# A change to a kernel

A Trainium2 kernel in raw Bass. Each change is traced through the code before it is run; then its result is given, and at the end why.

## The inputs

From the reference program:

~~~python
D_MODEL = 1024
BATCH = 1
SEQ = 512
DEPTH = 1
ROPE_THETA = 500000.0
NORM_EPS = 1e-6
BLOCK_Q = 128
MLA_HEADS = 8
MLA_NOPE_DIM = 64
MLA_ROPE_DIM = 32
MLA_QK_DIM = MLA_NOPE_DIM + MLA_ROPE_DIM
MLA_V_DIM = 64
MLA_Q_RANK = 384
MLA_KV_RANK = 256
MLA_WIDTH = MLA_HEADS * MLA_V_DIM
DIFF_HEADS = 4
DIFF_HEAD_DIM = 64
DIFF_V_DIM = 2 * DIFF_HEAD_DIM
DIFF_ROT_DIM = DIFF_HEAD_DIM // 4
DIFF_QK_WIDTH = DIFF_HEADS * 2 * DIFF_HEAD_DIM
DIFF_WIDTH = DIFF_HEADS * DIFF_V_DIM
N_BRANCHES = 2
IN_SIZES = (MLA_Q_RANK, MLA_KV_RANK, MLA_ROPE_DIM, DIFF_QK_WIDTH, DIFF_QK_WIDTH, DIFF_WIDTH, N_BRANCHES * D_MODEL)
IN_WIDTH = MLA_Q_RANK + MLA_KV_RANK + MLA_ROPE_DIM + 2 * DIFF_QK_WIDTH + DIFF_WIDTH + N_BRANCHES * D_MODEL
FFN_HIDDEN = ((-(-8 * D_MODEL // 3) + 255) // 256) * 256
CHUNK = 64
Q_BLOCK = 128
HEAD_DIM = 64
FOX_HEADS = 8
DSA_HEADS = 8
IDX_HEADS = 8
IDX_DIM = 32
TOPK_MAX = 256
ROPE_FRACTION = 4
D_FF = 2816
N_SUBLAYERS = 3
FOX_WIDTH = FOX_HEADS * HEAD_DIM
def setup_inputs(seed=0):
    out = dict(first_inputs(seed))
    for name, value in second_inputs(seed + 1).items():
        if name != "x":
            out[name + "_2"] = value
    return out
def setup_inputs(seed=0):
    import zlib
    import numpy as np
    out = dict(_drawn_inputs(seed))
    spreads = {}
    factors = {'norm_mix_g': 3.104,
     'b_gate': 3.25,
     'mla_q_norm_g': 8.0,
     'mla_kv_norm_g': 8.0,
     'diff_lambda_k1': 8.0,
     'diff_lambda_q2': 8.0,
     'diff_subln_g': 6.659,
     'norm_ffn_g': 4.01,
     'norm_final_g': 2.887,
     'ada_b_2': 3.695,
     'norm_g_2': 4.34,
     'fox_f_bias_2': 64.0,
     'fox_qk_g_2': 8.0,
     'dsa_qk_g_2': 8.0}
    for name, (base, spread) in spreads.items():
        noise = np.random.default_rng([zlib.crc32(name.encode()), seed]).standard_normal(out[name].shape)
        drawn = base * np.exp(spread * noise) if base else spread * noise
        out[name] = jnp.asarray(drawn.astype(out[name].dtype))
    for name, factor in factors.items():
        out[name] = (out[name] * factor).astype(out[name].dtype)
    return out
~~~

## The kernel

This version passes the check below. Parts that the changes do not touch are left out, as marked.

~~~python
from contextlib import ExitStack
import numpy as np
import concourse.bass as bass
from concourse import mybir
F32 = mybir.dt.float32
F32R = mybir.dt.float32r
I32 = mybir.dt.int32
BF16 = mybir.dt.bfloat16
ALU = mybir.AluOpType
ACT = mybir.ActivationFunctionType
AX = mybir.AxisListType.X
P = 128
S = 512
D = 1024
DT = D // P
FF = 2816
FT = FF // P
NB = S // P
EPS = 1e-6
# ... lines 20 to 27 left out
COLS = {}
# ... lines 29 to 33 left out
    COLS[_name] = (_at, _n)
    _at += _n
NCOLS = _at
SQUARES = ("ident", "ones", "halves", "rot_a", "rot_p", "rot_i", "rot_m", "causal", "chunked")
NSQ = len(SQUARES)
# ... lines 39 to 50 left out
def build(nc, wst, ada, xT, cols_d, squares_d, pos1_d, pos2_d, lams_d, out):
    ctx = ExitStack()
    with ctx:
        used_sems = {}
        def sem(name):
            if name not in used_sems:
                used_sems[name] = ctx.enter_context(nc.semaphore(name))
            return used_sems[name]
        region = ctx.enter_context(nc.sbuf_tensor("region", [P, 207 * KB // 4], F32))
        base = 0
        if nc.sbuf_base - 207 * KB > 0:
            base = nc.sbuf_base - 207 * KB
# ... lines 63 to 69 stand in the diff
        XH, XL = at("XH", 16, [P, DT, S], F32R), at("XL", 32, [P, DT, S], F32R)
        RAW = [at(f"RAW{j}", 48 + 4 * j, [P, 1024]) for j in range(3)]
        HI = [at(f"HI{j}", 60 + 4 * j, [P, 1024], F32R) for j in range(3)]
        LO = [at(f"LO{j}", 72 + 4 * j, [P, 1024], F32R) for j in range(3)]
        ADA = [at(f"ADA{j}", 84 + 4 * j, [P, 1024]) for j in range(2)]
        ACC = at("ACC", 92, [P, 1024])
        RB = at("RB", 96, [P, 2, S])
        SQ = at("SQ", 100, [P, 2, S])
        Y = at("Y", 104, [P, 2, S])
        T = at("T", 108, [P, 2, S])
        SQC = at("SQC", 112, [P, NSQ, P])
        CO = at("CO", 116.5, [P, NCOLS])
        MOD = at("MOD", 117.25, [P, 9 * DT])
        SM = at("SM", 117.625, [P, 96])
        IDENT_B, CAUSAL_B = at("IDENT_B", 206, [P, P], BF16), at("CAUSAL_B", 206.25, [P, P], BF16)
        SM2 = at("SM2", 206.5, [P, 48])
        A0 = 118
# ... lines 87 to 101 left out
        VM = at("VM", A0 + 28, [P, NB, S])
        KM = [at("KM0", A0 + 80, [P, 4, S]), at("KM1", A0, [P, 4, S])]
# ... lines 104 to 109 stand in the diff
        IQ, IK, DK2 = at("IQ", A0 + 48, [P, 2, S]), at("IK", A0 + 52, [P, S]), at("DK2", A0 + 54, [P, S])
        DVW = at("DVW", A0 + 56, [P, NB, 72])
# ... lines 112 to 130 left out
        SQV = {n: SQC[:, k, :] for k, n in enumerate(SQUARES)}
        def col(name, k=0, n=1, rows=slice(0, P)):
            a = COLS[name][0] + k
            return CO[rows, a:a + n]
        NMX, NBI, RSU, RIN = (SM[:, 4 * k:4 * k + 4] for k in range(4))
        LAM = SM[:, 16:24]
        SSD = SM[:, 24:40]
        RSD = SM[:, 40:56]
        M8 = SM[:, 56:64]
        GM = SM[:, 64:72]
        HG = SM[:, 72:80]
        PIH = SM[:, 80:81]
        EPSC = SM[:, 81:82]
        CND = SM[:, 88:96]
        FOXQ_G, DSAQ_G = SM[:, 82:83], SM[:, 83:84]
# ... lines 146 to 154 stand in the diff
        SPLIT_TB = np.cumsum([0] + [n[0] if n[4] is not None else 0 for n in NORMS]).tolist()
        def repeat(eng, times, body):
# ... lines 157 to 192 left out
        XA = {"out1": 0, "down1": DT, "down2": 2 * DT, "out2": 3 * DT, "down3": 4 * DT}
        OUT_T = [(OD, OTH1, OTL1, 4, 1), (OM, OTH1, OTL1, 0, 0), (OF, OTH2, OTL2, 0, 2), (OS, OTH2, OTL2, 4, 3)]
# ... lines 195 to 204 stand in the diff
                for j in range(3):
                    sp.wait_ge(sem("lo_ready"), 3 * i + j + 1)
                    sp.dma_start(RAW[j][:], wst[3 * i + (j + 3)]).then_inc(sem(f"raw{j}"), 16)
            repeat(sp, (NCH - 3) // 3, more)
            for n in range(3 + (NCH - 3) // 3 * 3, NCH):
                sp.wait_ge(sem("lo_ready"), n - 2)
                sp.dma_start(RAW[n % 3][:], wst[n]).then_inc(sem(f"raw{n % 3}"), 16)
            for t in range(DT):
                sp.wait_ge(sem("x_added"), XA["down3"] + t + 1)
                sp.dma_start(out[:, t, :], X[:, t, :]).then_inc(sem("stored"), 16)
            sp.wait_ge(sem("stored"), 16 * DT)
# ... lines 216 to 222 stand in the diff
                for j in range(2):
                    pool.wait_ge(sem("ada_added"), 2 * i + j + 1)
                    pool.dma_start(ADA[j][:], ada[2 * i + (j + 2)]).then_inc(sem(f"ada{j}"), 16)
            pool.wait_ge(sem("rotated"), 1)
            pool.wait_ge(sem("split_lo"), SPLIT_TB[3])
# ... lines 228 to 232 left out
            pool.dma_start(POS2[:].bitcast(I32), pos2_d.partition_broadcast(P)).then_inc(sem("pos_loaded"), 16)
# ... lines 234 to 238 left out
            def link(ins):
                pool_steps[0] += 1
                ins.then_inc(sem("f_link"), 1)
                pool.wait_ge(sem("f_link"), pool_steps[0])
# ... lines 243 to 250 left out
            for k, s in ((2, 1.0), (3, -1.0)):
                pool.tensor_scalar(FW[0:8, k, :], FW[0:8, a, :], s, None, ALU.mult).then_inc(sem("f_scaled"), 1)
# ... lines 253 to 256 left out
        def _(pe):
            mm = nc.tensor.matmul
# ... lines 259 to 264 left out
            def split_product(bank, w, blocks, tiles, moving, first=True, last=True, between={}):
                hi, lo = HI[w][:], LO[w][:]
# ... lines 267 to 280 left out
            def keep_warm(n):
                for _ in range(n):
                    mm(PS[:, 5, :], SQV["ident"], SQC[:, 0:4, :].rearrange("p n m -> p (n m)"), start=True,
                       stop=True)
            def norm(k):
                keep_warm(WARM[k][0])
# ... lines 287 to 305 stand in the diff
                if k:
                    pe.wait_ge(sem("normed"), NTB[k])
                for b in range(NB):
                    tok = slice(b * P, (b + 1) * P)
                    ins = nc.tensor.transpose(PS[:, 6, tok], RB[:, 1, tok], SQV["ident"])
                ins.then_inc(sem("rstd"), 1)
            def behind(k, n0, banks):
                ws = [chunk(n0 + g, 0, 0) for g in range(2)]
                for t in range(DT):
                    pe.wait_ge(sem("split_lo"), SPLIT_TB[k] + t + 1)
                    for g in range(2):
                        ins = split_product(PS[:, banks[g], :], ws[g], (t,), (t,), (XH, XL), first=t == 0,
                                            last=t == DT - 1)
                        if t == DT - 1:
                            used(ins)
            def rotate(q, src, perm, bank):
                mm(PS[:, bank, :], SQV[perm], src, start=True, stop=True).then_inc(sem("rot_mm"), 1)
# ... lines 323 to 348 left out
            def project_in2():
# ... lines 350 to 352 left out
                def spread(k):
# ... lines 354 to 357 left out
                    for b in range(NB):
                        tok = slice(b * P, (b + 1) * P)
                        ins = nc.tensor.transpose(PS[:, 4, tok], RB[:, q % 2, tok], SQV["ident"])
# ... lines 361 to 389 left out
                for j in range(IN2_STEPS):
# ... lines 391 to 399 left out
                        amid[4] = lambda: rotation(turning[0])
                    if j >= DOTS_FROM:
# ... lines 402 to 408 stand in the diff
                    if j == len(IN2):
                        pe.wait_ge(sem("in_copied"), e0 + len(IN2))
                        pe.wait_ge(sem("rot_read"), ROT_BASE["in2"] + len(ROT2))
                    if j >= len(IN2):
                        used(value_rows(j - len(IN2), w, amid))
                        continue
                    if j >= 3:
                        pe.wait_ge(sem("in_copied"), e0 + j - 2)
                    used(split_product(PS[:, j % 3, :], w, range(8), range(8), (XH, XL), between=amid))
# ... lines 418 to 474 left out
            def attention(a):
                at_ = ATT[a]
                n0 = FIRST["gates2"] + DT * (a - 2)
                def gate_blocks(u, part):
# ... lines 479 to 485 left out
                    ins = split_product(PS[:, 7, :], (n0 + u // 4) % 3, (b,), (b,), (XH, XL),
                                        first=b == 0, last=b == 7)
# ... lines 488 to 523 left out
            def turn(a):
                src, _, _, _, g = OUT_T[a]
# ... lines 526 to 566 left out
            def ffn(f, k):
                all_released()
                n0 = FIRST[f"up{f + 1}"]
                def three(i, tiles=3):
                    for j in range(tiles):
                        if not (isinstance(i, int) and i == 0):
                            pe.wait_ge(sem("hid"), 3 * i + (FT * f + j - 2))
                        if isinstance(i, int) and i == 0 and j == 0:
                            behind(k, n0, (0, 1))
                            continue
                        for g in range(2):
                            w = chunk(n0 + 2 * j + g, 6, i)
                            if f == 0 and j == 2 and g == 1 and tiles == 3:
                                ada_sum_loop(i)
                            used(split_product(PS[:, 2 * j + g, :], w, range(8), range(8), (XH, XL)))
                def ada_sum_loop(i):
                    pe.wait_ge(sem("ada_added"), 8 * i + 24)
                    pe.wait_ge(sem("mod"), i + 2)
                    for t in range(8):
                        ins = mm(PS[:, 7, t:t + 1], ACC[:, t * P:(t + 1) * P], SQV["ones"][:, 0:1],
                                 start=True, stop=True)
                    ins.then_inc(sem("ada_summed"), 1)
                three(0)
                with pe.Fori(1, 7) as i:
                    three(i)
                three(7, tiles=1)
                pe.wait_ge(sem("hid"), FT * f + FT - 2)
                released["hid"] += FT
                n0 = FIRST[f"down{f + 1}"]
                def two(i):
                    for j in range(2):
                        if not (isinstance(i, int) and i == 0):
                            pe.wait_ge(sem("x_added"), 2 * i + (XA[f"down{f + 1}"] + j - 1))
                        for g, blocks in enumerate(LAST_DOWN):
                            w = chunk(n0 + 3 * j + g, 6, i)
                            if isinstance(i, int) and i == 0 and j == 0:
                                pe.wait_ge(sem("hid_lo"), FT * f + 8 * g + blocks)
                            used(split_product(PS[:, 2 + j, :], w, range(blocks), range(8 * g, 8 * g + blocks),
                                               (HIDH, HIDL), first=g == 0, last=g == 2))
                two(0)
# ... lines 607 to 613 stand in the diff
            all_released()
            pe.wait_ge(sem("rotated"), len(ROT1))
            attention(0)
            pe.wait_ge(sem("onorm"), NU)
            pe.wait_ge(sem("split_lo"), SPLIT_TB[3])
# ... lines 619 to 641 left out
            out_proj(0, MH1, ML1)
            norm(3)
# ... lines 644 to 652 stand in the diff
            pe.wait_ge(sem("hnormed"), len(NRM2))
            pe.wait_ge(sem("dots_read"), NDOTS)
# ... lines 655 to 661 left out
            turn(3)
            pe.wait_ge(sem("turned_lo"), 16)
# ... lines 664 to 671 stand in the diff
            def split_hi(n0, step=0, i=0):
                n0 += 2
                if isinstance(i, int):
                    n0, step, i = n0 + step * i, 0, 0
                    if n0 >= NCH:
                        return
                if step == 0:
                    act.wait_ge(sem(f"raw{n0 % 3}"), 16 * (n0 // 3 + 1))
                    if n0 >= 3:
                        act.wait_ge(sem("chunk_used"), n0 - 2)
                else:
                    act.wait_ge(sem(f"raw{n0 % 3}"), (16 * step // 3) * i + 16 * (n0 // 3 + 1))
                    act.wait_ge(sem("chunk_used"), step * i + (n0 - 2))
                A(HI[n0 % 3][:], RAW[n0 % 3][:], ACT.Copy).then_inc(sem("hi_ready"), 1)
            def square(k, t, i=0):
                src = NORMS[k][1]
                if isinstance(i, int):
                    t, i = t + 2 * i, 0
                    if t >= 2:
                        act.wait_ge(sem("sum_added"), SAB[k] + t - 1)
                    elif k:
                        act.wait_ge(sem("sq_summed"), k)
# ... lines 694 to 700 stand in the diff
                g, oh = NORMS[k][3:5]
                act.wait_ge(sem("normed"), NTB[k] + t + 1)
                if isinstance(g, str):
                    A(oh[:, t, :], Y[:, t % 2, :], ACT.Copy).then_inc(sem("split_hi"), 1)
                else:
                    shift = 3 * g * DT + t
                    A(oh[:, t, :], Y[:, t % 2, :], ACT.Identity, bias=MOD[:, shift:shift + 1])\
                        .then_inc(sem("split_hi"), 1)
# ... lines 709 to 722 stand in the diff
                act.wait_ge(sem("angle"), k + 1)
                A(tab[:, 1, :], Y[:, 0, :], ACT.Sin).then_inc(sem("sin"), 1)
                A(Y[:, 1, :], Y[:, 0, :], ACT.Abs).then_inc(sem("absolute"), 1)
                act.wait_ge(sem("absolute"), k + 1)
                A(tab[:, 0, :], Y[:, 1, :], ACT.Sin, bias=PIH, scale=-1.0).then_inc(sem("table"), 1)
            def token_copies(n0, nchunks, dest, width):
                for j in range(nchunks):
                    split_hi(n0 + j)
                act.wait_ge(sem("chunk_used"), n0 + nchunks)
                for b in range(NB):
                    A(dest[:, b, :], PS[:, b, 0:width], ACT.Copy).then_inc(sem("v_copied"), 1)
# ... lines 734 to 754 left out
            def project_in2():
                n0 = FIRST["in2"]
                for j in range(IN2_STEPS):
# ... lines 758 to 765 left out
                    if j == FORGET_AT:
                        act.wait_ge(sem("f_z"), 1)
                        A(FW[0:8, 1, :], FW[0:8, 0, :], ACT.Abs).then_inc(sem("f_act"), 1)
                        act.wait_ge(sem("f_act"), 1)
                        A(FW[0:8, 2, :], FW[0:8, 1, :], ACT.Exp, scale=-1.0).then_inc(sem("f_act"), 1)
                        act.wait_ge(sem("f_act"), 2)
                        A(FW[0:8, 3, :], FW[0:8, 2, :], ACT.Ln, bias=1.0).then_inc(sem("f_act"), 1)
# ... lines 773 to 810 left out
            def attention(a):
                at_ = ATT[a]
                n0 = FIRST["gates2"] + DT * (a - 2)
                for u in range(NU + 2):
# ... lines 815 to 821 left out
                    if u >= 2:
# ... lines 823 to 827 left out
                        A(at_["PT"][v % 2][:, 0:n], PS[:, 3 + v % 2, 0:n], ACT.Copy).then_inc(sem("pt_copied"), 1)
# ... lines 829 to 841 left out
            def turn(a):
                src, oh, ol, f0, g = OUT_T[a]
                for f in range(4):
                    k = 4 * g + f
                    act.wait_ge(sem("turned"), k + 1)
                    A(oh[:, f0 + f, :], PS[:, 6 + k % 2, :], ACT.Copy,
                      scale=GM[:, 0:1] if a == 0 else 1.0).then_inc(sem("turned_hi"), 1)
            def merge(b):
                n0 = FIRST[f"merge{b + 1}"]
                def pair(i):
                    for j in range(2):
                        for g in range(2):
                            split_hi(n0 + 3 * j + g, 6, i)
                            act.wait_ge(sem("chunk_used"), 6 * i + (n0 + 3 * j + g + 1))
                            if b == 0:
                                bias = CO[:, bass.ds(COLS["b_gate"][0] + DT * g + j + 2 * i, 1)]
                            else:
                                bias = 0.0
                            if not (isinstance(i, int) and 8 * b + 2 * i + j == 0):
                                act.wait_ge(sem("merged"), 2 * i + (DT * b + j))
                            A(T[:, g, :], PS[:, 4 * j + g, :], ACT.Sigmoid, bias=bias).then_inc(sem("gate"), 1)
                        if isinstance(i, int) and j == 0:
                            turn(1)
                            turn(0)
                        split_hi(n0 + 3 * j + 2, 6, i)
                        act.wait_ge(sem("merged"), 2 * i + (8 * b + j + 1))
                        A((MH1, MH2)[b][:, bass.ds(2 * i + j, 1), :], Y[:, j:j + 1, :], ACT.Copy)\
                            .then_inc(sem("merged_hi"), 1)
                pair(0)
# ... lines 871 to 877 stand in the diff
                        act.wait_ge(sem("x_added"), XA[f"out{b + 1}"] + m)
                        square(k, m - 1)
                act.wait_ge(sem("x_added"), XA[f"out{b + 1}"] + DT)
                norm(k, first=DT - 1)
            def ffn(f):
                n0 = FIRST[f"up{f + 1}"]
                def three(i, tiles=3):
                    for j in range(tiles):
                        split_hi(n0 + 2 * j, 6, i)
                        if not (isinstance(i, int) and i == 0 and j == 0):
                            hidden(3 * i + (j - 1))
                        act.wait_ge(sem("chunk_used"), 6 * i + (n0 + 2 * j + 1))
                        A(SILU[j], PS[:, 2 * j, :], ACT.Silu).then_inc(sem("silu"), 1)
                        split_hi(n0 + 2 * j + 1, 6, i)
                def hidden(t):
                    act.wait_ge(sem("hid"), t + (FT * f + 1))
                    A(HIDH[:, bass.ds(t, 1), :], Y[:, 0:1, :], ACT.Copy).then_inc(sem("hid_hi"), 1)
                three(0)
                with act.Fori(1, 7) as i:
                    three(i)
                three(7, tiles=1)
                hidden(FT - 1)
                n0 = FIRST[f"down{f + 1}"]
                def two(i):
                    for j in range(2):
                        for g in range(3):
# ... lines 904 to 910 stand in the diff
                    table(3, TAB_I2)
                with act.Fori(1, 3) as i:
                    two(i)
# ... lines 914 to 931 stand in the diff
                split_hi(FIRST["uq"] + j)
                act.wait_ge(sem("chunk_used"), FIRST["uq"] + j + 1)
                for r in range(2):
                    m = 2 * j + r
                    if m < 4:
                        A(QM[0:64, 2 * m, :], PS[0:64, m, :], ACT.Copy, scale=MLA_SCALE).then_inc(sem("half_copied"), 1)
                        A(QM[0:64, 2 * m + 1, :], PS[64:128, m, :], ACT.Copy, scale=MLA_SCALE).then_inc(sem("proj_copied"), 1)
                    else:
                        A(Y[:, m - 4, :], PS[:, m, :], ACT.Copy, scale=MLA_SCALE).then_inc(sem("proj_copied"), 1)
            split_hi(FIRST["uk"])
            act.wait_ge(sem("chunk_used"), FIRST["uk"] + 1)
            for m in range(4):
                for r in range(2):
                    h = 2 * m + r
                    A(KM[h // 4][0:64, h % 4, :], PS[64 * r:64 * r + 64, m, :], ACT.Copy)\
# ... lines 947 to 950 left out
            A(RSD, SSD, ACT.Sqrt, bias=EPSC, scale=1.0 / P).then_inc(sem("diff_std"), 1)
            act.wait_ge(sem("g_sub_scaled"), 1)
# ... lines 953 to 959 stand in the diff
            attention(3)
# ... lines 961 to 964 left out
            ffn(2)
        @block.vector
        def _(v):
            V = nc.vector
            def split_lo(n0, step=0, i=0):
                n0 += 2
                if isinstance(i, int):
                    n0, step, i = n0 + step * i, 0, 0
                    if n0 >= NCH:
                        return
# ... lines 975 to 981 stand in the diff
            def add_square(k, t, i=0):
                if isinstance(i, int):
                    t, i = t + 2 * i, 0
                    if t:
                        v.wait_ge(sem("sum_added"), SAB[k] + t)
                else:
                    v.wait_ge(sem("sum_added"), 2 * i + (SAB[k] + t))
# ... lines 989 to 994 stand in the diff
                    v.wait_ge(sem("rstd"), k)
                V.tensor_copy(RB[:, 1, :].rearrange("p (b n) -> p b n", b=NB),
                              NR.unsqueeze(2).to_broadcast([P, NB, P])).then_inc(sem("expanded"), 1)
            def norm(k):
# ... lines 999 to 1022 stand in the diff
                if s > 0:
                    v.wait_ge(sem("split_hi"), s)
# ... lines 1025 to 1030 stand in the diff
                V.scalar_tensor_tensor(out=Y[:, t % 2, :], in0=src[:, t, :], scalar=scale, in1=PS[:, 6, :],
                                       op0=ALU.mult, op1=ALU.mult).then_inc(sem("normed"), 1)
            def lo(k, t):
                g, oh, ol = NORMS[k][3:]
                v.wait_ge(sem("split_hi"), SPLIT_TB[k] + t + 1)
                if not isinstance(g, str):
                    shift = 3 * g * DT + t
                    V.scalar_tensor_tensor(out=ol[:, t, :], in0=Y[:, t % 2, :], scalar=MOD[:, shift:shift + 1],
                                           in1=oh[:, t, :].bitcast(F32), op0=ALU.add, op1=ALU.subtract)\
                        .then_inc(sem("split_lo"), 1)
                    return
                V.tensor_tensor(ol[:, t, :], Y[:, t % 2, :], oh[:, t, :].bitcast(F32), ALU.subtract)\
                    .then_inc(sem("split_lo"), 1)
            steps = [0]
            def link(ins):
                steps[0] += 1
                ins.then_inc(sem("dve_link"), 1)
                v.wait_ge(sem("dve_link"), steps[0])
# ... lines 1049 to 1053 left out
            def angles(k, pos, freq):
                if k % 2:
                    v.wait_ge(sem("table"), k)
                link(V.tensor_scalar(Y[:, 1, :], pos, col(freq), None, ALU.mult))
                link(V.tensor_scalar(RB[:, 1, :], Y[:, 1, :], 1.0 / two_pi, MAGIC, ALU.mult, ALU.add))
                link(V.tensor_scalar(RB[:, 1, :], RB[:, 1, :], -MAGIC, None, ALU.add))
                for c in (C1, C2, C3):
                    link(V.scalar_tensor_tensor(out=Y[:, 1, :], in0=RB[:, 1, :], scalar=-c, in1=Y[:, 1, :],
                                                op0=ALU.mult, op1=ALU.add))
                V.tensor_scalar(Y[:, 0, :], Y[:, 1, :], 3.1415925, -3.1415925, ALU.min, ALU.max)\
                    .then_inc(sem("angle"), 1)
            def ada_piece(a0, step=0, i=0):
# ... lines 1066 to 1078 left out
                if kt == 0:
                    V.tensor_scalar(ACC[:], ADA[j][:], CND[:, 0:1], None, ALU.mult).then_inc(sem("ada_added"), 1)
# ... lines 1081 to 1092 left out
            def rope(q, bank, dst, tab, rows=slice(0, P), signal="rotated"):
                v.wait_ge(sem("rot_mm"), q + 1)
                ins = V.tensor_tensor(T[rows, 0, :], PS[rows, bank, :], tab[rows, 1, :], ALU.mult)
# ... lines 1096 to 1125 left out
                        v.wait_ge(sem("rstd"), k + 1)
                        scaled(k, j - first)
                        lo(k, j - first)
            def head_norm(k):
# ... lines 1130 to 1133 left out
                if t[0] in ("foxq", "foxk"):
                    dst = QF if t[0] == "foxq" else KF
                    g = FOXQ_G if t[0] == "foxq" else col("fox_g", 1)
                    for r in range(2):
                        rows = slice(64 * r, 64 * r + 64)
                        ins = V.scalar_tensor_tensor(
                            out=dst[0:64, 2 * t[1] + r, :], in0=R[rows, k % 4, :], scalar=g[rows, :],
                            in1=roots[rows, :], op0=ALU.mult, op1=ALU.mult)
                elif t[0] == "dsaq":
                    ins = V.scalar_tensor_tensor(out=t[1], in0=R[:, k % 4, :], scalar=DSAQ_G,
                                                 in1=roots, op0=ALU.mult, op1=ALU.mult)
                else:
                    ins = V.scalar_tensor_tensor(out=MISC[0:64, :], in0=MISC[0:64, :],
# ... lines 1147 to 1231 left out
            def attention(a):
                at_ = ATT[a]
                for u in range(NU + 3):
# ... lines 1235 to 1246 left out
                    if u >= 3:
# ... lines 1248 to 1256 left out
                        if a == 0:
                            dst = OD[:, i, (h // 2) * P:(h // 2 + 1) * P]
                            if h % 2:
                                ins = V.scalar_tensor_tensor(out=dst, in0=o, scalar=r, in1=dst, op0=ALU.mult,
# ... lines 1261 to 1267 left out
            def turn(a):
                src, oh, ol, f0, g = OUT_T[a]
                for f in range(4):
                    k = 4 * g + f
                    v.wait_ge(sem("turned_hi"), k + 1)
                    if a == 0:
                        ins = V.scalar_tensor_tensor(out=ol[:, f0 + f, :], in0=PS[:, 6 + k % 2, :], scalar=GM[:, 0:1],
                                                     in1=oh[:, f0 + f, :].bitcast(F32), op0=ALU.mult,
                                                     op1=ALU.subtract)
                    else:
                        ins = V.tensor_tensor(ol[:, f0 + f, :], PS[:, 6 + k % 2, :],
# ... lines 1279 to 1288 left out
            def merge(b):
                n0 = FIRST[f"merge{b + 1}"]
                mh, ml = ((MH1, ML1), (MH2, ML2))[b]
                def pair(i):
                    for j in range(2):
# ... lines 1294 to 1308 left out
                        V.tensor_tensor(Y[:, j, :], T[:, 0, :], T[:, 1, :], ALU.add).then_inc(sem("merged"), 1)
# ... lines 1310 to 1316 left out
            def merge_piece(i, j):
                kt = 2 * i + j
                if isinstance(i, int):
# ... lines 1320 to 1322 left out
                v.wait_ge(sem("ada_added"), kt)
                V.scalar_tensor_tensor(out=ACC[:], in0=ADA[j][:], scalar=CND[:, bass.ds(kt, 1)], in1=ACC[:],
# ... lines 1325 to 1331 stand in the diff
                for m in range(DT):
                    split_lo(n0 + m)
# ... lines 1334 to 1336 left out
                    if b == 0:
                        V.tensor_tensor(X[:, m, :], X[:, m, :], PS[:, m % 4, :], ALU.add)\
# ... lines 1339 to 1349 left out
            def ffn(f):
                n0 = FIRST[f"up{f + 1}"]
                def three(i, tiles=3):
                    for j in range(tiles):
# ... lines 1354 to 1356 left out
                        split_lo(n0 + 2 * j, 6, i)
# ... lines 1358 to 1360 left out
                        if earlier:
                            low(3 * i + (j - 1))
# ... lines 1363 to 1368 stand in the diff
                            ada_take(i + 2, loop=True)
                def multiply(i, j):
                    v.wait_ge(sem("chunk_used"), 6 * i + (n0 + 2 * j + 2))
                    v.wait_ge(sem("silu"), 3 * i + (FT * f + j + 1))
                    if not (isinstance(i, int) and FT * f + 3 * i + j == 0):
                        v.wait_ge(sem("hid_lo"), 3 * i + (FT * f + j))
                    V.tensor_tensor(Y[:, 0, :], SILU[j % 3], PS[:, 2 * (j % 3) + 1, :], ALU.mult)\
                        .then_inc(sem("hid"), 1)
                def low(t):
                    v.wait_ge(sem("hid_hi"), t + (FT * f + 1))
                    V.tensor_tensor(HIDL[:, bass.ds(t, 1), :], Y[:, 0:1, :], HIDH[:, bass.ds(t, 1), :].bitcast(F32),
                                    ALU.subtract).then_inc(sem("hid_lo"), 1)
# ... lines 1381 to 1385 left out
                low(FT - 1)
# ... lines 1387 to 1389 left out
                if f == 1:
                    v.wait_ge(sem("pos_loaded"), 32)
                    link(V.tensor_copy(POS2[:], POS2[:].bitcast(I32)))
# ... lines 1393 to 1399 stand in the diff
                            split_lo(n0 + 3 * j + g, 6, i)
                        v.wait_ge(sem("chunk_used"), 6 * i + (n0 + 3 * j + 3))
                        bank = PS[:, 2 + j:3 + j, :]
                        xt = X[:, bass.ds(2 * i + j, 1), :]
                        gate = (0, 2, 8)[f] * DT
                        if f == 0:
                            V.tensor_tensor(xt, xt, bank, ALU.add).then_inc(sem("x_added"), 1)
                        else:
                            V.scalar_tensor_tensor(out=xt, in0=bank,
# ... lines 1409 to 1415 stand in the diff
                with v.Fori(1, 3) as i:
# ... lines 1417 to 1454 stand in the diff
                split_lo(FIRST["dv1"] + j)
            v.wait_ge(sem("lam_exp"), 1)
            link(V.tensor_tensor(LAM[:, 4:5], LAM[:, 3:4], LAM[:, 2:3], ALU.subtract))
            link(V.tensor_scalar(LAM[:, 4:5], LAM[:, 4:5], -(0.8 - 0.6), None, ALU.add))
            attention(0)
            V.tensor_scalar(GM[:, 0:1], col("g_sub"), 1.0 - (0.8 - 0.6), None, ALU.mult)\
# ... lines 1461 to 1463 left out
            for r in range(2):
# ... lines 1465 to 1467 left out
                for h in range(4):
                    rows = slice(32 * h, 32 * h + 32)
                    ins = V.tensor_tensor(QM[64:96, 4 * r + h, :], T[rows, 0, :], T[rows, 1, :], ALU.add)
                ins.then_inc(sem("q_rotated"), 1)
                v.wait_ge(sem("q_rotated"), r + 1)
            split_lo(FIRST["uv"])
            attention(1)
            v.wait_ge(sem("g_sub_scaled"), 1)
# ... lines 1476 to 1482 stand in the diff
            project_in2()
            V.tensor_copy(MASK[0][:], SQV["chunked"]).then_inc(sem("selected"), 1)
            v.wait_ge(sem("scored"), NDOTS)
            for i in range(1, NB):
                d = BIAS[i][:, i * P:(i + 1) * P]
                link(V.tensor_tensor(d, d, SQV["chunked"], ALU.add))
# ... lines 1489 to 1552 left out
def _freq(rot, period):
    half = rot // 2
    f = (THETA ** (-np.arange(half) * 2.0 / rot)).astype(np.float32)
    col = np.zeros(P, np.float32)
# ... lines 1557 to 1575 left out
    for n, src in (("fox_g", a["fox_qk_g_2"][0]), ("dsa_g", a["dsa_qk_g_2"][0])):
# ... lines 1577 to 1591 left out
        for first, half in spans:
# ... lines 1593 to 1619 left out
~~~

## The check

Each version is built for the chip and then run in the instruction-level simulator with its race detector on. The run must end, and the outputs must be finite and agree with the reference within bounds. A version can fail by a data race, a semaphore race, a deadlock, NaN or inf, wrong values, a read of memory that it has not written, or a refusal by the build. The simulator fills memory that was never written with NaN and refuses most reads of bytes that still belong to an earlier tile.

## Change 1, to the kernel above

~~~diff
--- before.py
+++ after.py
@@ -63,7 +63,7 @@
         def at(name, kb, shape, dt=F32):
             return nc.alloc_sbuf_tensor_at(name, shape, dt, offset=base + int(kb * KB))
         PS = ctx.enter_context(nc.psum_tensor("PS", [P, 8, S], F32))
-        WARM = [(4, 1, 2), None, None, (1, 1, 2), (1, 1, 2), (1, 1, 2), (1, 1, 2), (1, 1, 2)]
+        WARM = [(4, 1, 2), None, None, (1, 1, 2), (1, 1, 1), (1, 1, 2), (1, 1, 2)]
         FV_BANKS = (0, 1, 2, 5)
         FORGET_AT = 9
         X = at("X", 0, [P, DT, S])
@@ -104,6 +104,7 @@
         OM = at("OM", A0 + 36, [P, NB, S])
         OTH1, OTL1 = at("OTH1", A0 + 60, [P, 8, S], F32R), at("OTL1", A0 + 12, [P, 8, S], F32R)
         MH1, ML1 = at("MH1", A0 + 28, [P, 8, S], F32R), at("ML1", A0 + 44, [P, 8, S], F32R)
+        LAMS = at("LAMS", A0 + 44, [P, S])
         QF, KF = at("QF", A0, [P, 8, S]), at("KF", A0 + 16, [P, 8, S])
         VF = at("VF", A0 + 32, [P, NB, S])
         DQ2 = at("DQ2", A0 + 40, [P, 4, S])
@@ -146,9 +147,15 @@
         NSTD, NR = SM2[:, 0:4], SM2[:, 4:8]
         HSTD = [SM2[:, 8 + 8 * k:16 + 8 * k] for k in range(2)]
         HR = [SM2[:, 24 + 8 * k:32 + 8 * k] for k in range(2)]
+        SM3 = at("SM3", 206.6875, [P, 24])
+        FSTD, FR, FV = SM3[:, 0:8], SM3[:, 8:16], SM3[:, 16:24]
+        G_BOTH = SM2[:, 40:48]
+        EPS2C = SM[:, 84:85]
+        S_X, S_XG = PS[:, 7, 8:12], PS[:, 7, 12:16]
+        SUM_G = T[:, 0, :]
         NORMS = [
             (DT, X, D, "g_mix", XH, XL), (3, LATQ, QR, "g_q", LQH, LQL), (2, LATK, KVR, "g_kv", LKH, LKL),
-            (DT, X, D, "g_ffn", XH, XL), (DT, X, D, "g_final", None, None),
+            (DT, X, D, "g_ffn", XH, XL),
             (DT, X, D, 0, XH, XL), (DT, X, D, 1, XH, XL), (DT, X, D, 2, XH, XL)]
         NTB = np.cumsum([0] + [n[0] for n in NORMS]).tolist()
         SAB = np.cumsum([0] + [n[0] - 1 for n in NORMS]).tolist()
@@ -195,10 +202,10 @@
         block = ctx.enter_context(nc.Block())
         @block.sync
         def _(sp):
+            sp.dma_start(CO[:], cols_d).then_inc(sem("columns_loaded"), 16)
             for t in range(4):
                 sp.dma_start(X[:, 2 * t:2 * t + 2, :], xT[:, 2 * t:2 * t + 2, :]).then_inc(sem(f"x_loaded{t}"), 16)
-            sp.dma_start(CO[:], cols_d).then_inc(sem("consts_loaded"), 16)
-            sp.dma_start(SQC[:], squares_d).then_inc(sem("consts_loaded"), 16)
+            sp.dma_start(SQC[:], squares_d).then_inc(sem("squares_loaded"), 16)
             for j in range(3):
                 sp.dma_start(RAW[j][:], wst[j]).then_inc(sem(f"raw{j}"), 16)
             def more(i):
@@ -216,7 +223,7 @@
         @block.gpsimd
         def _(pool):
             pool.dma_start(T[:, 0, :].bitcast(I32), pos1_d.partition_broadcast(P)).then_inc(sem("pos_loaded"), 16)
-            pool.dma_start(SQ[:, 0, 0:256], lams_d.partition_broadcast(P)).then_inc(sem("lams_loaded"), 16)
+            pool.dma_start(LAMS[:, 0:256], lams_d.partition_broadcast(P)).then_inc(sem("lams_loaded"), 16)
             for j in range(2):
                 pool.dma_start(ADA[j][:], ada[j]).then_inc(sem(f"ada{j}"), 16)
             def ada_more(i):
@@ -287,19 +294,34 @@
                 norm_sums(k)
                 keep_warm(WARM[k][1])
                 norm_spread(k)
+                if k == 4:
+                    pe.wait_ge(sem("final_expanded"), 1)
+                    for b in range(NB):
+                        tok = slice(b * P, (b + 1) * P)
+                        ins = nc.tensor.transpose(PS[:, 7, tok], RB[:, 0, tok], SQV["ident"])
+                    ins.then_inc(sem("final_spread"), 1)
                 keep_warm(WARM[k][2])
             def norm_sums(k):
                 nt = NORMS[k][0]
                 pe.wait_ge(sem("sum_added"), SAB[k + 1])
                 if k:
                     pe.wait_ge(sem("stds"), k)
+                if k == 5:
+                    pe.wait_ge(sem("finished"), DT)
                 for b in range(NB):
                     mm(PS[:, 7, 8 + b:9 + b], RB[:, 0, b * P:(b + 1) * P], SQV["ones"][:, 0:1],
                        start=b == 0, stop=False)
                 pe.wait_ge(sem("squared"), NTB[k + 1])
                 for b in range(NB):
                     ins = mm(PS[:, 7, 8 + b:9 + b], SQ[:, (nt - 1) % 2, b * P:(b + 1) * P],
-                             SQV["ones"][:, 0:1], start=False, stop=b == NB - 1)
+                             SQV["ones"][:, 0:1], start=False, stop=b == NB - 1 and k != 4)
+                if k == 4:
+                    pe.wait_ge(sem("g_squared"), DT)
+                    pe.wait_ge(sem("g_sum_added"), DT)
+                    for b in range(NB):
+                        for n, src in enumerate((SUM_G, Y[:, 1, :])):
+                            ins = mm(PS[:, 7, 12 + b:13 + b], src[:, b * P:(b + 1) * P], SQV["ones"][:, 0:1],
+                                     start=False, stop=n == 1 and b == NB - 1)
                 ins.then_inc(sem("sq_summed"), 1)
             def norm_spread(k):
                 pe.wait_ge(sem("expanded"), k + 1)
@@ -402,7 +424,7 @@
                         for r, b in enumerate((0, 3, 6)):
                             amid[b] = lambda r=r: index_scores(3 * (j - DOTS_FROM) + r)
                     if j == 0:
-                        behind(6, n0, (0, 1))
+                        behind(5, n0, (0, 1))
                     if j < 2:
                         continue
                     w = chunk(n0 + j, 0, 0)
@@ -607,7 +629,7 @@
                 with pe.Fori(1, 4) as i:
                     two(i)
                 released["x_added"] += DT
-            pe.wait_ge(sem("consts_loaded"), 32)
+            pe.wait_ge(sem("squares_loaded"), 16)
             norm(0)
             project_in1()
             token_major(FIRST["dv1"], 4, 2, 512, (XH, XL))
@@ -644,9 +666,8 @@
             ada_sum(1, 7)
             ffn(0, 3)
             norm(4)
+            ffn(1, 4)
             norm(5)
-            ffn(1, 5)
-            norm(6)
             project_in2()
             all_released()
             pe.wait_ge(sem("hstd"), len(NRM2))
@@ -664,8 +685,8 @@
             branch2()
             pe.wait_ge(sem("merged_lo"), 16)
             out_proj(1, MH2, ML2)
-            norm(7)
-            ffn(2, 7)
+            norm(6)
+            ffn(2, 6)
         @block.scalar
         def _(act):
             A = nc.scalar.activation
@@ -694,7 +715,19 @@
                 else:
                     act.wait_ge(sem("sum_added"), 2 * i + (SAB[k] + t - 1))
                 A(SQ[:, t % 2:t % 2 + 1, :], src[:, bass.ds(2 * i + t, 1), :], ACT.Square).then_inc(sem("squared"), 1)
+            def square_g(t, i=0):
+                if isinstance(i, int):
+                    t, i = t + 2 * i, 0
+                if not isinstance(i, int) or t >= 2:
+                    act.wait_ge(sem("g_sum_added"), 2 * i + t)
+                A(Y[:, t % 2:t % 2 + 1, :], X[:, bass.ds(2 * i + t, 1), :], ACT.Square,
+                  scale=CO[:, bass.ds(2 * i + (COLS["g_final"][0] + t), 1)]).then_inc(sem("g_squared"), 1)
             def stds(k):
+                if k == 4:
+                    act.wait_ge(sem("fused_sums"), 2)
+                    A(FSTD[:, 0:4], FV[:, 0:4], ACT.Sqrt, bias=EPS2C, scale=1.0 / D).then_inc(sem("fused_std"), 1)
+                    A(FSTD[:, 4:8], FV[:, 4:8], ACT.Sqrt, bias=EPSC, scale=1.0 / D).then_inc(sem("stds"), 1)
+                    return
                 act.wait_ge(sem("sq_summed"), k + 1)
                 A(NSTD, PS[:, 7, 8:12], ACT.Sqrt, bias=EPSC, scale=1.0 / NORMS[k][2]).then_inc(sem("stds"), 1)
             def high(k, t):
@@ -709,14 +742,10 @@
             def norm(k, first=0):
                 nt, src, width, g, oh, ol = NORMS[k]
                 for t in range(first, nt):
-                    if k == 0 and t % 2 == 0:
-                        act.wait_ge(sem(f"x_loaded{t // 2}"), 16)
-                    if k == 5:
-                        act.wait_ge(sem("normed"), NTB[5] - DT + t + 1)
                     square(k, t)
+                    if k == 4:
+                        square_g(t)
                 stds(k)
-                if oh is None:
-                    return
                 for t in range(nt):
                     high(k, t)
             def table(k, tab):
@@ -871,7 +900,7 @@
                 with act.Fori(1, 4) as i:
                     pair(i)
             def out_proj(b):
-                k = (3, 7)[b]
+                k = (3, 6)[b]
                 for m in range(DT):
                     split_hi(FIRST[f"out{b + 1}"] + m)
                     if m:
@@ -904,7 +933,11 @@
                             split_hi(n0 + 3 * j + g, 6, i)
                         if f < 2 and not (isinstance(i, int) and i == 0 and j == 0):
                             act.wait_ge(sem("x_added"), 2 * i + (XA[f"down{f + 1}"] + j))
-                            square((4, 6)[f], j - 1, i)
+                            square(4 + f, j - 1, i)
+                            if f == 0:
+                                square_g(j - 1, i)
+                if f == 0:
+                    act.wait_ge(sem("hid_lo"), FT)
                 two(0)
                 if f == 1:
                     table(2, TAB_A2)
@@ -914,18 +947,22 @@
                 two(3)
                 if f < 2:
                     act.wait_ge(sem("x_added"), XA[f"down{f + 1}"] + DT)
-                    norm((4, 6)[f], first=DT - 1)
-            split_hi(-2)
-            split_hi(-1)
+                    norm(4 + f, first=DT - 1)
             act.wait_ge(sem("eps_set"), 1)
-            act.wait_ge(sem("lams_used"), 1)
-            norm(0)
-            act.wait_ge(sem("consts_loaded"), 32)
+            act.wait_ge(sem("columns_loaded"), 16)
             A(CND, col("cond", 0, DT), ACT.Silu).then_inc(sem("cond_ready"), 1)
             table(0, TAB_A1)
             table(1, TAB_P1)
+            for t in range(DT):
+                if t % 2 == 0:
+                    act.wait_ge(sem(f"x_loaded{t // 2}"), 16)
+                square(0, t)
+            split_hi(-2)
+            split_hi(-1)
+            norm(0, first=DT)
             project_in1()
             token_copies(FIRST["dv1"], 4, DV, 512)
+            act.wait_ge(sem("lams_used"), 2)
             A(LAM[:, 2:4], LAM[:, 0:2], ACT.Exp).then_inc(sem("lam_exp"), 1)
             attention(0)
             for j in range(3):
@@ -953,7 +990,6 @@
             merge(0)
             out_proj(0)
             ffn(0)
-            norm(5)
             ffn(1)
             project_in2()
             attention(2)
@@ -975,7 +1011,20 @@
                 v.wait_ge(sem("hi_ready"), n0 + 1 if step == 0 else step * i + (n0 + 1))
                 V.tensor_tensor(LO[n0 % 3][:], RAW[n0 % 3][:], HI[n0 % 3][:].bitcast(F32), ALU.subtract)\
                     .then_inc(sem("lo_ready"), 1)
+            def add_square_g(t, i=0):
+                if isinstance(i, int):
+                    t, i = t + 2 * i, 0
+                if not isinstance(i, int) or t:
+                    v.wait_ge(sem("g_sum_added"), 2 * i + t + 1)
+                v.wait_ge(sem("g_squared"), 2 * i + (t + 1))
+                V.tensor_tensor(SUM_G, SUM_G, Y[:, t % 2, :], ALU.add).then_inc(sem("g_sum_added"), 1)
+            def finish(t):
+                v.wait_ge(sem("final_spread"), 1)
+                V.scalar_tensor_tensor(out=X[:, t, :], in0=X[:, t, :], scalar=col("g_final", t),
+                                       in1=PS[:, 7, :], op0=ALU.mult, op1=ALU.mult).then_inc(sem("finished"), 1)
             def clear_sum(k):
+                if k == 5:
+                    v.wait_ge(sem("final_spread"), 1)
                 if k:
                     v.wait_ge(sem("sq_summed"), k)
                 link(V.memset(RB[:, 0, :], 0.0))
@@ -989,6 +1038,19 @@
                 v.wait_ge(sem("squared"), 2 * i + (NTB[k] + t + 1))
                 V.tensor_tensor(RB[:, 0, :], RB[:, 0, :], SQ[:, t % 2, :], ALU.add).then_inc(sem("sum_added"), 1)
             def roots_of(k):
+                if k == 4:
+                    v.wait_ge(sem("sq_summed"), 5)
+                    V.tensor_copy(FV[:, 4:8], S_X).then_inc(sem("fused_sums"), 1)
+                    v.wait_ge(sem("fused_sums"), 1)
+                    V.scalar_tensor_tensor(out=FV[:, 0:4], in0=FV[:, 4:8], scalar=EPS, in1=S_XG, op0=ALU.mult,
+                                           op1=ALU.add).then_inc(sem("fused_sums"), 1)
+                    v.wait_ge(sem("stds"), 5)
+                    link(V.reciprocal(FR, FSTD))
+                    v.wait_ge(sem("rstd"), 4)
+                    for n, name in ((0, "expanded"), (4, "final_expanded")):
+                        V.tensor_copy(RB[:, 0 if n else 1, :].rearrange("p (b n) -> p b n", b=NB),
+                                      FR[:, n:n + 4].unsqueeze(2).to_broadcast([P, NB, P])).then_inc(sem(name), 1)
+                    return
                 v.wait_ge(sem("stds"), k + 1)
                 link(V.reciprocal(NR, NSTD))
                 if k:
@@ -999,24 +1061,12 @@
                 nt, src, width, g, oh, ol = NORMS[k]
                 roots_of(k)
                 v.wait_ge(sem("rstd"), k + 1)
-                if k == 4:
-                    clear_sum(5)
                 for t in range(nt):
-                    if oh is None:
-                        V.scalar_tensor_tensor(out=src[:, t, :], in0=src[:, t, :], scalar=col(g, t),
-                                               in1=PS[:, 6, :], op0=ALU.mult, op1=ALU.mult)\
-                            .then_inc(sem("normed"), 1)
-                        if t:
-                            add_square(5, t - 1)
-                        continue
                     scaled(k, t)
                     if t >= 1:
                         lo(k, t - 1)
-                if oh is not None:
-                    lo(k, nt - 1)
-                    v.wait_ge(sem("split_lo"), SPLIT_TB[k + 1])
-                else:
-                    v.wait_ge(sem("normed"), NTB[k + 1])
+                lo(k, nt - 1)
+                v.wait_ge(sem("split_lo"), SPLIT_TB[k + 1])
             def scaled(k, t):
                 nt, src, width, g, oh, ol = NORMS[k]
                 s = SPLIT_TB[k] + t - 1
@@ -1025,6 +1075,8 @@
                     v.wait_ge(sem("split_lo"), s)
                 if isinstance(g, str):
                     scale = col(g, t)
+                elif k == 4:
+                    scale = G_BOTH[:, t:t + 1]
                 else:
                     gain = (3 * g + 1) * DT + t
                     scale = MOD[:, gain:gain + 1]
@@ -1325,7 +1377,7 @@
                                        op0=ALU.mult, op1=ALU.add).then_inc(sem("ada_added"), 1)
             def out_proj(b):
                 n0 = FIRST[f"out{b + 1}"]
-                k = (3, 7)[b]
+                k = (3, 6)[b]
                 clear_sum(k)
                 if b == 0:
                     ada_take(0, bank=5)
@@ -1363,6 +1415,9 @@
                         if f == 0 and tiles == 3 and j < 2:
                             ada_piece(18 + 4 * j, 8, i)
                         split_lo(n0 + 2 * j + 1, 6, i)
+                        if f == 1 and isinstance(i, int) and i == 0:
+                            for t in range(3 * j, min(3 * j + 3, DT)):
+                                finish(t)
                         if f == 0 and tiles == 3 and j < 2:
                             ada_piece(19 + 4 * j, 8, i)
                         if f == 0 and tiles == 3 and j == 2:
@@ -1393,7 +1448,10 @@
                     v.wait_ge(sem("hid_lo"), 2 * FT)
                     angles(2, POS2[:], "freq_a")
                 if f < 2:
-                    clear_sum((4, 6)[f])
+                    clear_sum(4 + f)
+                if f == 0:
+                    v.wait_ge(sem("hid_lo"), FT)
+                    link(V.memset(SUM_G, 0.0))
                 def two(i):
                     for j in range(2):
                         for g in range(3):
@@ -1409,7 +1467,9 @@
                                                    scalar=MOD[:, bass.ds(2 * i + (gate + j), 1)], in1=xt,
                                                    op0=ALU.mult, op1=ALU.add).then_inc(sem("x_added"), 1)
                         if f < 2 and not (isinstance(i, int) and i == 0 and j == 0):
-                            add_square((4, 6)[f], j - 1, i)
+                            add_square(4 + f, j - 1, i)
+                            if f == 0:
+                                add_square_g(j - 1, i)
                 two(0)
                 if f == 1:
                     angles(3, POS2[:], "freq_i")
@@ -1417,38 +1477,41 @@
                     two(i)
                 two(3)
                 if f < 2:
-                    norm((4, 6)[f])
+                    norm(4 + f)
             def modulation():
                 v.wait_ge(sem("mod"), 9)
                 for s in range(3):
                     c = MOD[:, (3 * s + 1) * DT:(3 * s + 2) * DT]
                     link(V.tensor_scalar(c, c, 1.0, None, ALU.add))
                     link(V.tensor_tensor(c, c, col("g2", s * DT, DT), ALU.mult))
+                link(V.tensor_tensor(G_BOTH, MOD[:, DT:2 * DT], col("g_final", 0, DT), ALU.mult))
                 for s in (0, 2):
                     c = MOD[:, (3 * s + 2) * DT:(3 * s + 3) * DT]
                     link(V.tensor_scalar(c, c, 0.5, None, ALU.mult))
             link(V.memset(PIH, float(np.pi / 2)))
+            link(V.memset(EPS2C, EPS * EPS))
             V.memset(EPSC, EPS).then_inc(sem("eps_set"), 1)
+            clear_sum(0)
             v.wait_ge(sem("pos_loaded"), 16)
-            v.wait_ge(sem("consts_loaded"), 32)
+            v.wait_ge(sem("columns_loaded"), 16)
+            link(V.tensor_copy(T[:, 0, :], T[:, 0, :].bitcast(I32)))
+            angles(0, T[:, 0, :], "freq_a")
+            angles(1, T[:, 0, :], "freq_p")
             v.wait_ge(sem("lams_loaded"), 16)
             for j in range(2):
-                link(V.tensor_tensor(SQ[:, 1, 64 * j:64 * j + 64], SQ[:, 0, 128 * j:128 * j + 64],
-                                     SQ[:, 0, 128 * j + 64:128 * j + 128], ALU.mult))
-                V.tensor_reduce(LAM[:, j:j + 1], SQ[:, 1, 64 * j:64 * j + 64], AX, ALU.add)\
-                    .then_inc(sem("lams_used" if j else "lam_half"), 1)
+                link(V.tensor_tensor(LAMS[:, 256 + 64 * j:320 + 64 * j], LAMS[:, 128 * j:128 * j + 64],
+                                     LAMS[:, 128 * j + 64:128 * j + 128], ALU.mult))
+                V.tensor_reduce(LAM[:, j:j + 1], LAMS[:, 256 + 64 * j:320 + 64 * j], AX, ALU.add)\
+                    .then_inc(sem("lams_used"), 1)
+            for t in range(DT - 1):
+                add_square(0, t)
             split_lo(-2)
             split_lo(-1)
-            clear_sum(0)
-            for t in range(DT - 1):
-                add_square(0, t)
+            v.wait_ge(sem("table"), 2)
             norm(0)
-            link(V.tensor_copy(T[:, 0, :], T[:, 0, :].bitcast(I32)))
+            v.wait_ge(sem("squares_loaded"), 16)
             link(V.tensor_copy(IDENT_B[:], SQV["ident"]))
             link(V.tensor_copy(CAUSAL_B[:], SQV["causal"]))
-            angles(0, T[:, 0, :], "freq_a")
-            angles(1, T[:, 0, :], "freq_p")
-            v.wait_ge(sem("table"), 2)
             v.wait_ge(sem("cond_ready"), 1)
             project_in1()
             for j in range(4):
@@ -1476,7 +1539,6 @@
             merge(0)
             out_proj(0)
             ffn(0)
-            norm(5)
             ffn(1)
             link(V.tensor_scalar(FOXQ_G, col("fox_g", 0), 0.125, None, ALU.mult))
             link(V.tensor_scalar(DSAQ_G, col("dsa_g", 0), 0.125, None, ALU.mult))
~~~

### Trace

1. Hunks in order.
- WARM loses one entry (7 left), matching NORMS.
- LAMS is new at A0+44.
- New names: SM3 (FSTD, FR, FV), G_BOTH in SM2, EPS2C in SM, S_X/S_XG in PSUM bank 7, SUM_G = T[:,0]. NORMS drops g_final.
- SP: `columns_loaded` and `squares_loaded` replace `consts_loaded`. Pool: lams go to LAMS.
- PE: norm(4) sums two quantities in bank 7 columns 8:16 and spreads a second root over bank 7. norm(5) waits `finished`. Indices are renumbered.
- ACT: `square_g`, fused `stds(4)`, a reordered prologue, a `hid_lo` wait before `two(0)`.
- DVE: `add_square_g`, `finish`, fused `roots_of(4)`, G_BOTH in modulation, a SUM_G memset, a reordered prologue.

2. Space. SM2 is 48 floats, 192 B = 0.1875 KiB, so it ends at 206.6875. SM3 starts there and takes 96 B, ending at 206.78125 of 207 KiB. HR[1] ends at column 40 of SM2 and G_BOTH takes 40:48. EPS2C takes SM column 84, between DSAQ_G (83) and CND (88). All fit.

3. Algebra. Final norm followed by the modulated norm gives x·g / sqrt(mean(x²g²) + eps·(mean(x²) + eps)). FV[0:4] = EPS·S_X + S_XG, scaled by 1/D with bias EPS². G_BOTH is the modulated gain times g_final. The formula is right. The STT takes FV from SBUF and S_XG from PSUM, so only one tensor input is in PSUM, which is legal.

4. Prologue. Does ACT overwrite SQ while lams are read? Lams now sit in LAMS, so SQ has no earlier user. `square(0,t)` waits `sum_added` ≥ t-1 from t=2; t=7 waits 6, which add_square(0,5) supplies. `clear_sum(0)` is linked before the adds. Y is used by angles 0 and 1, then `v.wait_ge(sem("table"), 2)` stands before norm(0) rewrites it. ACT runs both tables before the squares, and DVE issues both angles before the adds, so no cycle arises. What else occupies A0+44 early is in left-out lines; no guess is made.

5. `consts_loaded` removal. PE waits `squares_loaded` 16; DVE waits it before IDENT_B; ACT and DVE wait `columns_loaded` 16 before col(). Each is a single DMA's full 16. `lams_used` is now raised twice and ACT waits 2 before the Exp. These close.

6. Bank 7 in norm(4). One `start` at b=0 clears the written-bits of the whole bank; the other first writes at columns 9..15 find clear bits and overwrite, and the second writes add. The Trainium skill's PSUM page states this for disjoint columns. The later transposes over bank 7 wait `final_expanded`, which DVE raises after its reads of S_X and S_XG. `finish` waits `final_spread`, and the next writer, norm_sums(5), waits `finished` 8. That closes.

7. SUM_G and Y in ffn(0). Can ACT write Y while `low` reads Y[:,0]? `act.wait_ge(sem("hid_lo"), FT)` precedes `two(0)`. DVE's memset of T[:,0] likewise waits `hid_lo` FT, after every SILU read. The bytes are free.

8. Semaphore `g_sum_added`. Its only printed increment is in `add_square_g`: `V.tensor_tensor(SUM_G, SUM_G, Y[:, t % 2, :], ALU.add).then_inc(sem("g_sum_added"), 1)`. The memset is `link(V.memset(SUM_G, 0.0))`, and link does `ins.then_inc(sem("dve_link"), 1)`. So after the memset `g_sum_added` is 0. Is every wait consistent with a start at 0?

9. First trips on DVE, f=0. `two(0)`, j=0 makes no call. j=1 calls add_square_g(0, 0): i is int and t=0, so the sum wait is skipped; it waits `g_squared` ≥ 1. ACT's square_g(0,0) has t<2 and no wait, so `g_squared` reaches 1. The add runs and `g_sum_added` becomes 1.

10. Next trip, `Fori(1, 3)` with i=1, j=0: add_square_g(-1, i). i is not int, so `v.wait_ge(sem("g_sum_added"), 2 * i + t + 1)` asks for 2-1+1 = 2. The semaphore is 1, and the instruction that would make it 2 is the add behind this wait, on the same queue. On ACT, square_g(-1, i) waits 2·1-1 = 1, which is met, but ACT never raises `g_sum_added`. Is the formula of add_square different? There the wait for element e is `2 * i + (SAB[k] + t)`, exactly e earlier adds past the base; the new one asks e+1.

11. Could another increment exist? The name is new in this change and every added line is printed: PE only waits on it (`pe.wait_ge(sem("g_sum_added"), DT)`), ACT only waits in square_g, DVE increments once per add. The total is also short: adds cover elements 0..6 (two(3) gives t=5 and t=6), i.e. 7, while PE asks for 8. All three waits count one increment more than the code gives, as if the memset raised it.

12. Propagation. DVE stops in the first loop trip of ffn(0)'s down projection. It issues no further split_lo or x_added; PE then waits for LO chunks, ACT for x_added, SP for `lo_ready`. Nothing else frees DVE.

13. Remaining places. `finish` writes X after norm(4) has waited for its split_lo, and the next X access in ffn(1)'s down comes after `hid`/`hid_hi` round trips. clear_sum(5) waits `final_spread` before clearing RB[:,0]. behind(4), behind(5) and ffn(2,6) match the renumbered NORMS. No fault there.

14. Weighing. The earlier part of the run shows no fault on the printed lines. The self-wait of step 10 is certain on every schedule and stops the run midway, before the output is stored. The forecast is a deadlock on `g_sum_added`.

Verdict before the run: it deadlocks (chance of passing: 3 in 100).

### Result

The version deadlocked.

~~~text
DeadlockException: Deadlock detected!
simulate(): machine quiescent with 40 timeline(s) still parked — deadlock:
  core 0 I-10896: parked on SemWait { wait: SyncWait { sync_type: semaphore, id: 156, ant_name: Some("g_sum_added"), wait_mode: sem_ge_reg, wait_value: None, wait_reg: Some("DVE_tmp_10880") }, receive_overhead_ns: 11 }
  core 0 I-12838: parked on SemWait { wait: SyncWait { sync_type: semaphore, id: 109, ant_name: Some("lo_ready"), wait_mode: sem_ge_reg, wait_value: None, wait_reg: Some("SP_tmp_172") }, receive_overhead_ns: 0 }
  core 0 I-12876: parked on SemWait { wait: SyncWait { sync_type: semaphore, id: 156, ant_name: Some("g_sum_added"), wait_mode: sem_ge_reg, wait_value: None, wait_reg: Some("Activation_tmp_8001") }, receive_overhead_ns: 4 }
  core 0 I-264: parked on SemWait { wait: SyncWait { sync_type: semaphore, id: 110, ant_name: Some("x_added"), wait_mode: sem_ge_imm, wait_value: Some(16), wait_reg: None }, receive_overhead_ns: 8 }
  core 0 I-3074: parked on SemWait { wait: SyncWait { sync_type: semaphore, id: 109, ant_name: Some("lo_ready"), wait_mode: sem_ge_reg, wait_value: None, wait_reg: Some("PE_tmp_3071") }, receive_overhead_ns: 29 }
[cut]
~~~

## Trying a fix

Step 10 found it: `DVE_tmp_10880` fits the first looped wait for 2 with `g_sum_added` at 1, and `Activation_tmp_8001` the next square's wait for 2. The list is cut. The memset must supply the missing count; this one place mends all three waiters.

~~~diff
--- before.py
+++ after.py
@@ -1452,5 +1452,6 @@
                 if f == 0:
                     v.wait_ge(sem("hid_lo"), FT)
-                    link(V.memset(SUM_G, 0.0))
+                    V.memset(SUM_G, 0.0).then_inc(sem("g_sum_added"), 1)
+                    v.wait_ge(sem("g_sum_added"), 1)
                 def two(i):
                     for j in range(2):
~~~

With the memset counted, add e finds e + 1, square e finds the add of element e - 2 done, and PE finds 1 + 7 = 8. The wait for 1 keeps the first add behind the memset. The new risk is in what never ran: the fused roots, `finish` over bank 7, and norm(4)'s read of `G_BOTH`; the place where `modulation` is called is left out. The printed waits there close, so a pass is likely. Chance of passing: 87 in 100.

The patched version passed the check.

The pass confirms that the count now closes for DVE, ACT and PE, though the patched version was not run on a chip. The patch cures the fault: the memset supplies the missing increment. The wait for 1 holds DVE where `link` already held it, so no overlap and no part of the change is given up, and the printed lines show no other place to mend. That `modulation` runs before norm(4) rests on left-out lines; the pass alone speaks for it.

## Why change 1 failed

The deciding rule is the code's arithmetic: a wait for at least a count can be met only by increments that are issued ahead of it or on another queue, and no other printed line raises `g_sum_added`. Before the change this sum did not exist, and `add_square`, whose sum is also cleared through `link`, asks for exactly the adds already made. A chip would hang too (not run); the Trainium skill, "Debugging Trainium Hangs", lists unsatisfiable semaphore waits as a cause.

The trace in hindsight. The trace's forecast was right. Step 10 decided it; steps 8, 9 and 11 recount correctly.

Step 12 is false in "ACT for x_added". DVE raises `x_added` to 11 before it parks, ACT's wait there is 2+8+1 = 11, and ACT stops in `square_g(0, i)` on `g_sum_added` ≥ 2, as the message's Activation register shows. The waiter on `x_added` 16, I-264, is not named; likely it is the Pool queue, in left-out lines.

Step 7 rests on left-out lines for which bytes SILU covers, and step 4 leaves the neighbours of LAMS open. The patched version passed with both placements as they were, so the check found no fault in either.

To carry over. When a change adds a semaphore that counts steps, count its increments from zero, including whether an initial clear raises that semaphore or only a link semaphore. Compare the count with every wait on it: those of the first loop trips and the last fixed one, here PE's wait for 8.
